# A change to a kernel

A Trainium2 kernel in Tile. Each change is traced through the code before it is run; then its result is given, and at the end why.

## The inputs

From the reference program:

~~~python
D_MODEL = 1024
BATCH = 1
SEQ = 512
DEPTH = 2
HEAD_DIM = 64
CHUNK = 64
FOX_HEADS = 4
FOX_BLOCK = 128
GLA_HEADS = 4
GLA_LOWRANK = 16
GLA_TAU = 16.0
RET_HEADS = 4
ROPE_THETA = 10000.0
SSD_HEADS = 8
SSD_GROUPS = 2
SSD_STATE = 64
SSD_CONV = 4
SSD_INNER = SSD_HEADS * HEAD_DIM
SSD_CONV_CH = SSD_INNER + 2 * SSD_GROUPS * SSD_STATE
FOX_W = FOX_HEADS * HEAD_DIM
GLA_W = GLA_HEADS * HEAD_DIM
RET_W = RET_HEADS * HEAD_DIM
N_BRANCH = 4
FFN_HIDDEN = ((8 * D_MODEL + 3 * 256 - 1) // (3 * 256)) * 256
NORM_EPS = 1e-6
IN_SPLITS = (FOX_W, FOX_W, FOX_W, FOX_HEADS,
             GLA_W, GLA_W, GLA_W, GLA_LOWRANK, GLA_W,
             RET_W, RET_W, RET_W, RET_W,
             SSD_INNER, SSD_CONV_CH, SSD_HEADS,
             N_BRANCH * D_MODEL)
N_IN = sum(IN_SPLITS)
kernel_name = 'hybrid_fox_gla_ret_ssd_trunk'
~~~

The reference program's inputs, by name, type and shape:

~~~text
x: float32 [1, 512, 1024]
positions: int32 [1, 512]
ln1: float32 [2, 1024]
ln2: float32 [2, 1024]
w_in: float32 [2, 1024, 8220]
fox_bf: float32 [2, 4]
fox_qn: float32 [2, 64]
fox_kn: float32 [2, 64]
gla_w2: float32 [2, 16, 256]
gla_b: float32 [2, 256]
gla_norm: float32 [2, 64]
ret_norm: float32 [2, 64]
ssd_conv_w: float32 [2, 4, 768]
ssd_conv_b: float32 [2, 768]
ssd_dt_bias: float32 [2, 8]
ssd_a_log: float32 [2, 8]
ssd_d: float32 [2, 8]
ssd_norm: float32 [2, 512]
w_up_a: float32 [2, 256, 1024]
w_up_b: float32 [2, 256, 1024]
w_up_c: float32 [2, 256, 1024]
w_up_d: float32 [2, 512, 1024]
w_out: float32 [2, 1024, 1024]
w_ffn_in: float32 [2, 1024, 5632]
w_ffn_out: float32 [2, 2816, 1024]
~~~

## The kernel

This version passes the check below. Parts that the changes do not touch are left out, as marked.

~~~python
import math
from contextlib import ExitStack
import numpy as np
import concourse.bass as bass
import concourse.tile as tile
from concourse import mybir
from concourse._compat import with_exitstack
F32 = mybir.dt.float32
F32R = mybir.dt.float32r
I32 = mybir.dt.int32
AF = mybir.ActivationFunctionType
ALU = mybir.AluOpType
AX = mybir.AxisListType
PSUM = bass.MemoryType.PSUM
P = 128
S = 512
D = 1024
KD = D // P
NB = S // P
FFN = 2816
NF = FFN // P
DEPTH = 2
NH = 4
EPS = 1e-6
BIG = -3.0e38
C_FQ, C_FK, C_FV, C_FF = 0, 256, 512, 768
C_GQ, C_GK, C_GV, C_GLR, C_GR = 772, 1028, 1284, 1540, 1556
C_RQ, C_RK, C_RV, C_RG = 1812, 2068, 2324, 2580
C_Z, C_X, C_DT, C_G = 2836, 3348, 4116, 4124
SLAB = 8
AHEAD = 2
WARM = 11
TILE = 5.2
LAG = 1
PACE = (4.5, 5.0, 5.0, 7.5)
WIDE = 256 + 28
PARTS = (6, 6, 6, 4)
PLAIN = 2
FRONT = 26 * 8 + 24 + 2 * 16 + 32 * 8 + 80 + 64 + 2 * PLAIN * KD
BLOCKS = FRONT + NF * KD
TOKEN = (10, 11, 12, 25, 26, 41, 42)
SLABS = DEPTH * BLOCKS // SLAB
HK = KD // 2
H = S // 2
QUADS = DEPTH * (NF - PLAIN) // 2 * 4
LOGG = np.log(1.0 - 2.0 ** (-5.0 - np.arange(NH, dtype=np.float64)))
def _const_parts():
    i = np.arange(P)
    same = (i[:, None] // 64) == (i[None, :] // 64)
    up = (i[:, None] <= i[None, :]).astype(np.float64)
    perm = np.zeros((P, P))
    for m in range(P):
        if m % 64 < 32:
            perm[m + 32, m] = -1.0
        else:
            perm[m - 32, m] = 1.0
    dret = np.zeros((P, NH, P))
    rel = i[None, :] - i[:, None]
    for h in range(NH):
        dret[:, h, :] = np.where(rel >= 0, np.exp(np.maximum(rel, 0) * LOGG[h]), 0.0) * 0.125
    qdec = np.zeros((P, 2, P))
    for j in range(2):
        for half in range(2):
            qdec[64 * half:64 * half + 64, j, :] = np.exp((i + 1.0) * LOGG[2 * j + half])[None, :]
    kdec = np.exp((P - 1.0 - i)[:, None] * LOGG[None, :]) * 0.125
    inv = (10000.0 ** (-np.arange(32) / 32.0))[i % 32][:, None]
    sgn = np.repeat(np.array([-1.0] * 4 + [1.0] * 8)[None, :], P, 0)
    one = np.ones((P, 1))
    exact = [
        ("uo", np.concatenate([up, np.ones((P, P))], 1)),
        ("lst", (i[:, None] > i[None, :]).astype(np.float64)),
        ("bones", same.astype(np.float64)),
        ("ubd", up * same),
        ("perm", perm),
        ("sel8", ((i[:, None] % 8 == np.arange(8)[None]) & (i[:, None] < 64)).astype(np.float64)),
        ("sel4", ((i[:, None] % 4 == np.arange(4)[None]) & (i[:, None] % 32 < 16) & (i[:, None] < 64)).astype(np.float64)),
    ]
    return exact, [
        ("ident", np.eye(P)),
        ("dret", dret.reshape(P, -1)),
        ("qdec", qdec.reshape(P, -1)),
        ("kdec", kdec),
        ("inv", inv),
        ("sgn", sgn),
        ("blk8", (i[:, None] // 8 == np.arange(4)[None]).astype(np.float64)),
        ("blk4", (i[:, None] // 4 == np.arange(4)[None]).astype(np.float64)),
        ("eps", one * EPS),
        ("one", one),
        ("hpi", one * (math.pi / 2)),
    ]
def _layout(parts):
    off, at = {}, 0
    for n, w in parts:
        off[n] = (at, w)
        at += w
    return off, at
EXACT_OFF, EXACT_N = _layout([(n, a.shape[1]) for n, a in _const_parts()[0]])
CONST_OFF, CONST_N = _layout([(n, a.shape[1]) for n, a in _const_parts()[1]])
PAR_OFF, PAR_N = _layout([
    ("ln1", 8), ("ln2", 8), ("fqn", 1), ("fkn", 1), ("gn", 1), ("rn", 1), ("sn", 4),
    ("cw", 24), ("cb", 6), ("dsk", 4), ("b12", 12), ("alog", 8), ("w2", 256),
])
def _bits8(v):
    m, e = math.frexp(v)
    return math.ldexp(math.floor(m * 256) / 256, e)
def _two_pi_parts():
    r, out = 2 * math.pi, []
    for _ in range(3):
        c = _bits8(r)
        out.append(c)
        r -= c
    return out + [float(np.float32(r))]
@with_exitstack
def trunk(ctx: ExitStack, tc: tile.TileContext, keys, qkeys, xin, pos, wst, wsq, par, ext, cst, out):
    nc = tc.nc
    V, A, G, T = nc.vector, nc.scalar, nc.gpsimd, nc.tensor
    cp = ctx.enter_context(tc.tile_pool(name="cp", bufs=1))
    gap = [ctx.enter_context(tc.tile_pool(name="gap0", bufs=1))]
    wp = ctx.enter_context(tc.tile_pool(name="wp", bufs=3))
    gap.append(ctx.enter_context(tc.tile_pool(name="gap1", bufs=1)))
    bp = ctx.enter_context(tc.tile_pool(name="bp", bufs=1))
    np_ = ctx.enter_context(tc.tile_pool(name="np", bufs=4))
    sp = ctx.enter_context(tc.tile_pool(name="sp", bufs=3))
    pm = ctx.enter_context(tc.tile_pool(name="pm", bufs=4, space=PSUM))
    px = ctx.enter_context(tc.tile_pool(name="px", bufs=4, space=PSUM))
    uid = [0]
    def nm(s):
        uid[0] += 1
        return f"{s}{uid[0]}"
    def pad(pool, n):
        pool.tile([P, n // 4], F32, tag=nm("pad"), name=nm("pad"))
    def piece(tag, shift=0):
        t = wp.tile([P, SLAB * P + 64], F32R, tag=tag, name=nm(tag))
        return t[:, shift:shift + SLAB * P]
    pools = {}
    def phase(**bufs):
        if not pools:
            for g, n in zip(gap, (64, 256)):
                if n:
                    pad(g, n)
        st = ExitStack()
        pad(st.enter_context(tc.tile_pool(name=nm("gap"), bufs=1)), 128 if "fp" in bufs else 64)
        for n, b in bufs.items():
            pools[n] = st.enter_context(tc.tile_pool(name=nm(n), bufs=b, reuse_waits="tile"))
        return st
    def mixers():
        return phase(gp=2, vp=2, bd=1, tp=33)
    def TT(dtype=F32):
        return pools["tp"].tile([P, S], dtype, tag="t", name=nm("t"))
    def NT(dtype=F32):
        return np_.tile([P, S], dtype, tag="n", name=nm("n"))
    def FT(shape, dtype=F32):
        return pools["fp"].tile(shape, dtype, tag="f", name=nm("f"))
    def MM():
        return pm.tile([P, S], F32, tag="mm", name=nm("mm"))
    def MX():
        return px.tile([P, S], F32, tag="mx", name=nm("mx"))
    def SM(shape, tag, bufs=None):
        return sp.tile(shape, F32, tag=tag, name=nm(tag), bufs=bufs)
    def chunked(ap, n=NB):
        return ap.rearrange("p (c t) -> p c t", c=n)
    def mm(o, l, r, start, stop):
        T.matmul(o, lhsT=l, rhs=r, start=start, stop=stop, skip_group_check=True)
    def mm3(o, l, r, start, stop):
        (lh, ll), (rh, rl) = l, r
        mm(o, lh, rh, start, False)
        mm(o, lh, rl, False, False)
        mm(o, ll, rh, False, stop)
    def mm2(o, l, r, start, stop):
        pairs = [(a, r) for a in l] if isinstance(l, tuple) else [(l, b) for b in r]
        for i, (a, b) in enumerate(pairs):
            mm(o, a, b, start and i == 0, stop and i == 1)
    def split(src, hi, lo):
        A.copy(out=hi, in_=src)
        V.tensor_tensor(out=lo, in0=src, in1=hi.bitcast(F32), op=ALU.subtract)
        return hi, lo
    def split_tile(t):
        return split(t, TT(F32R), TT(F32R))
    def split_small(t, shape, tag):
        return split(t, sp.tile(shape, F32R, tag=tag + "h", name=nm(tag), bufs=1), sp.tile(shape, F32R, tag=tag + "l", name=nm(tag), bufs=1))
    seen = {"set": None, "last": None}
    def order(a, b):
        tc.add_manual_dep(a.ins, b.ins.name, mybir.DependencyInfo(mybir.DependencyClass.NoSync, mybir.DependencyReason.DATA), reason="table")
    def act(out, in_, func, **kw):
        want = {AF.Ln: "natural_log_exp_and_others", AF.Exp: "natural_log_exp_and_others", AF.Silu: "silu_and_others", AF.Sin: "silu_and_others", AF.Sigmoid: "sigmoid_and_others"}.get(func)
        pre = None
        if want and want != seen["set"]:
            pre = A.preload_act_table_set(want)
            if seen["last"] is not None:
                order(pre, seen["last"])
            seen["set"] = want
            seen["pre"] = pre
        i = A.activation(out=out, in_=in_, func=func, **kw)
        if want:
            order(i, seen["pre"])
            seen["last"] = i
        return i
    raw, ready = [], []
    cap = [SLABS]
    def load():
        n = len(raw)
        if n < SLABS:
            t = wp.tile([P, SLAB * P], F32, tag="wr", name=nm("wr"), bufs=2)
            for h in halves(n):
                nc.sync.dma_start(out=t[:, h], in_=wst[n][:, h])
            raw.append(t)
    def halves(n):
        w = SLAB * P
        return [slice(0, w // 2), slice(w // 2, w)] if n < 2 else [slice(0, w)]
    def convert():
        n = len(ready)
        if n < SLABS:
            far = n % (BLOCKS // SLAB) in TOKEN
            hi, lo = (piece("wh", 16), piece("wl", 48)) if far else (piece("wh"), piece("wl"))
            for h in halves(n):
                split(raw[n][:, h], hi[:, h], lo[:, h])
            ready.append((hi, lo))
            raw[n] = None
    def ahead(n):
        while len(ready) < min(SLABS, cap[0], n):
            if len(raw) == len(ready):
                load()
            convert()
    def block(*key, width=1):
        n = len(keys)
        if n % SLAB == 0:
            ahead(n // SLAB + AHEAD)
            if n // SLAB:
                ready[n // SLAB - 1] = None
        for i in range(width):
            keys.append(key[:-1] + (key[-1] + i * P,))
        i = n % SLAB
        hi, lo = ready[n // SLAB]
        sl = slice(i * P, (i + width) * P)
        return hi[:, sl], lo[:, sl]
    def wide(l, k):
        if k % 3 == 0:
            n = len(keys)
            assert n % SLAB == 0
            ahead(n // SLAB + AHEAD)
            keys.extend([("wide", l, k, 0)] * SLAB)
        hi, lo = ready[len(keys) // SLAB - 1]
        assert (len(keys) // SLAB - 1) % (BLOCKS // SLAB) in TOKEN
        sl = slice((k % 3) * WIDE, (k % 3 + 1) * WIDE)
        return hi[:, sl], lo[:, sl]
    scope = mixers()
    x = cp.tile([P, KD, S], F32, name="x")
    pr = cp.tile([P, DEPTH, PAR_N], F32, name="pr")
# ... lines 249 to 257 left out
    cs = cp.tile([P, CONST_N], F32, name="cs")
    cr = cp.tile([P, EXACT_N], F32R, name="cr")
    posi = []
    def constants():
        for o in range(0, EXACT_N, S):
            w = min(S, EXACT_N - o)
            t = TT()
            nc.scalar.dma_start(out=t[:, :w], in_=ext[:, o:o + w])
            G.tensor_copy(out=cr[:, o:o + w], in_=t[:, :w])
        nc.scalar.dma_start(out=cs, in_=cst)
        posi.append(TT(I32))
        nc.scalar.dma_start(out=posi[0], in_=pos)
        nc.scalar.dma_start(out=pr[:, 1:], in_=par[:, 1:])
    warm = TT()
    G.memset(warm, 0.0)
    wps = MM()
    for _ in range(WARM):
        mm(wps[:, :P], warm[:, :P], warm[:, :P], True, True)
    def C(n):
        o, w = CONST_OFF[n]
        return cs[:, o:o + w]
    def R(n):
        o, w = EXACT_OFF[n]
        return cr[:, o:o + w]
    ident = C("ident")
    lst, bones, ubd, perm, uo = (R(n) for n in ("lst", "bones", "ubd", "perm", "uo"))
    sel8 = R("sel8").rearrange("p (g r) -> p r g", g=2)
    sel4 = R("sel4")
    U, ones = uo[:, :P], uo[:, P:2 * P]
    Uf = U.bitcast(F32)
    dret = C("dret").rearrange("p (h t) -> p h t", h=NH)
    qdec = C("qdec").rearrange("p (h t) -> p h t", h=2)
    kdec = C("kdec")
    eps, one, hpi = C("eps"), C("one"), C("hpi")
    cosT = cp.tile([P, S], F32, name="cosT")
    sinT = cp.tile([P, S], F32, name="sinT")
    def rotary():
        ang = TT()
        V.tensor_copy(out=ang, in_=posi.pop())
        V.tensor_scalar(out=ang, in0=ang, scalar1=C("inv"), scalar2=None, op0=ALU.mult)
        n = TT()
        V.tensor_scalar(out=n, in0=ang, scalar1=1.0 / (2 * math.pi), scalar2=12582912.0, op0=ALU.mult, op1=ALU.add)
        V.tensor_scalar(out=n, in0=n, scalar1=-12582912.0, scalar2=None, op0=ALU.add)
        for c in _two_pi_parts():
            V.scalar_tensor_tensor(out=ang, in0=n, scalar=-c, in1=ang, op0=ALU.mult, op1=ALU.add)
        V.tensor_scalar(out=ang, in0=ang, scalar1=3.1415925, scalar2=-3.1415925, op0=ALU.min, op1=ALU.max)
        act(out=sinT, in_=ang, func=AF.Sin)
        act(out=n, in_=ang, func=AF.Abs)
        act(out=cosT, in_=n, func=AF.Sin, scale=-1.0, bias=hpi)
    def newton(r, total, width, a=None):
        a = TT() if a is None else a
        V.scalar_tensor_tensor(out=a, in0=total, scalar=width * EPS, in1=r, op0=ALU.add, op1=ALU.mult)
        V.scalar_tensor_tensor(out=a, in0=a, scalar=-0.5 / width, in1=r, op0=ALU.mult, op1=ALU.mult)
        V.scalar_tensor_tensor(out=r, in0=a, scalar=1.5, in1=r, op0=ALU.add, op1=ALU.mult)
    def rstd_of(total, width):
        r = NT()
        act(out=r, in_=total, func=AF.Ln, scale=1.0 / width, bias=eps)
        act(out=r, in_=r, func=AF.Exp, scale=-0.5)
        newton(r, total, width, NT())
        return r
    class Norm:
        def __init__(self, gain, shift=0):
            self.gain = gain
            self.hi, self.lo = (self.room(t, shift) for t in ("xh", "xl"))
            self.part = []
        def room(self, tag, shift):
            t = bp.tile([P, KD * S + P // 2], F32R, tag=tag, name=nm(tag))
            return t[:, shift:shift + KD * S].rearrange("p (k s) -> p k s", k=KD)
        def __getitem__(self, k):
            return self.hi[:, k], self.lo[:, k]
        def feed(self, k, squares=True):
            g = self.gain[:, k:k + 1]
            act(out=self.hi[:, k], in_=x[:, k], func=AF.Copy, scale=g)
            V.scalar_tensor_tensor(out=self.lo[:, k], in0=x[:, k], scalar=g, in1=self.hi[:, k].bitcast(F32), op0=ALU.mult, op1=ALU.subtract)
            if squares:
                self.square(k)
        def square(self, k):
            last = k == KD - 1
            sq = NT()
            act(out=sq, in_=x[:, k], func=AF.Square)
            if k < 2:
                self.part.append(sq)
            else:
                e = G if k % 2 else V
                e.tensor_tensor(out=self.part[k % 2], in0=self.part[k % 2], in1=sq, op=ALU.add)
            if last:
                V.tensor_tensor(out=self.part[0], in0=self.part[0], in1=self.part[1], op=ALU.add)
                self.sum = self.part[0]
        def rstd(self, tokens=False):
            ps = MM()
            mm2(ps, ones, split(self.sum, NT(F32R), NT(F32R)), True, True)
            if tokens:
                pt = MM()
# ... lines 351 to 353 left out
            if tokens:
                self.rt = SM([P, NB], "rt", 1)
                act(out=self.rt, in_=pt[:, :NB], func=AF.Ln, scale=1.0 / D, bias=eps)
                act(out=self.rt, in_=self.rt, func=AF.Exp, scale=-0.5)
                newton(self.rt, pt[:, :NB], D, SM([P, NB], "rta", 1))
    def group(name, l, cols, src, nk, hook=None):
        ps = [MX() for _ in cols]
        for k in range(nk):
            if hook and k == 4:
                hook()
            for i, c in enumerate(cols):
                mm3(ps[i], block(name, l, k, c), src[k], k == 0, k == nk - 1)
        return ps
    def proj(name, l, c, src, nk):
        ps = MM()
        for k in range(nk):
            mm3(ps, block(name, l, k, c), src[k], k == 0, k == nk - 1)
        return ps
    def layer(l, n1, scope):
        sbd = pools["bd"].tile([P, 7, 2, P], F32, name=nm("sbd"))
# ... lines 374 to 376 left out
        def PR(n):
            o, w = PAR_OFF[n]
            return pr[:, l, o:o + w]
        fill = []
        owed = [0.0]
        def pull(us):
            owed[0] += us
            while owed[0] > 0 and fill:
                cost, f = fill.pop(0)
                f()
                owed[0] -= cost
        def drain(gen, us):
            for want in gen:
                pull(us * (1 if want is None else want))
        def mix(a, b):
            n = max(len(a), len(b))
            return [t for i in range(n) for l_ in (a, b) for t in l_[i:i + 1]]
        xs = [None] * 6
        sz = [None] * 4
        cw, cb = PR("cw"), PR("cb")
        def conv(i, src):
            c = TT()
            V.tensor_scalar(out=c, in0=src, scalar1=cw[:, 18 + i:19 + i], scalar2=cb[:, i:i + 1], op0=ALU.mult, op1=ALU.add)
            for d in (1, 2, 3):
                kk = 3 - d
                V.scalar_tensor_tensor(out=c[:, d:], in0=src[:, :S - d], scalar=cw[:, kk * 6 + i:kk * 6 + i + 1], in1=c[:, d:], op0=ALU.mult, op1=ALU.add)
            act(out=c, in_=c, func=AF.Silu)
            xs[i] = c
        def scaled(ps, scale=None):
            t = TT()
            if scale is None:
                V.tensor_tensor(out=t, in0=ps, in1=n1.r, op=ALU.mult)
            else:
                V.scalar_tensor_tensor(out=t, in0=ps, scalar=scale, in1=n1.r, op0=ALU.mult, op1=ALU.mult)
            return t
        def first():
            for k in range(KD):
                n1.square(k)
            constants()
# ... lines 416 to 426 left out
        def keep(dst, i, c, scale=None):
            def go():
                dst[i] = scaled(proj("w_in", l, c, n1, KD), scale)
            return TILE, go
        def tokmajor(dst, c, stacked=False):
            st = {}
            def go(half):
                def f():
                    if half == 0:
                        if not stacked:
                            dst.append(vp.tile([P, NB, 256], F32, tag="v", name=nm("v")))
# ... lines 438 to 460 left out
        gv = [vp.tile([P, NB, 256], F32, tag="v", name=nm("v"))]
# ... lines 462 to 469 left out
        for tb in range(NB):
# ... lines 471 to 473 left out
            act(out=gv[0][:, tb], in_=pw[tb][:, :256], func=AF.Copy, scale=rt)
        sg = C("sgn").unsqueeze(1).broadcast_to([P, NB, 12])
        V.tensor_tensor(out=v12, in0=v12, in1=sg, op=ALU.mult)
        e12 = SM([P, NB, 12], "e12", 1)
        act(out=e12, in_=v12, func=AF.Abs)
        act(out=e12, in_=e12, func=AF.Exp, scale=-1.0)
        z12 = SM([P, NB, 12], "z12", 1)
        V.tensor_scalar(out=z12, in0=e12, scalar1=2.0, scalar2=None, op0=ALU.add)
        V.reciprocal(out=z12, in_=z12)
        V.tensor_tensor(out=z12, in0=z12, in1=e12, op=ALU.mult)
        V.tensor_tensor(out=e12, in0=z12, in1=z12, op=ALU.mult)
        acc = SM([P, NB, 12], "acc12", 1)
        V.tensor_scalar(out=acc, in0=e12, scalar1=2.0 / 17, scalar2=None, op0=ALU.mult)
        for d in (15, 13, 11, 9, 7, 5, 3):
            V.scalar_tensor_tensor(out=acc, in0=acc, scalar=2.0 / d, in1=e12, op0=ALU.add, op1=ALU.mult)
        V.scalar_tensor_tensor(out=acc, in0=acc, scalar=2.0, in1=z12, op0=ALU.add, op1=ALU.mult)
        s12 = SM([P, NB, 12], "s12", 1)
        V.scalar_tensor_tensor(out=s12, in0=v12, scalar=0.0, in1=acc, op0=ALU.max, op1=ALU.add)
        lf = SM([P, NB, 4], "lf", 1)
        V.tensor_scalar(out=lf, in0=s12[:, :, :4], scalar1=-1.0, scalar2=None, op0=ALU.mult)
        dt = s12[:, :, 4:]
        ea = SM([P, 8], "ea", 1)
        act(out=ea, in_=PR("alog"), func=AF.Exp)
        dta = SM([P, NB, 8], "dta", 1)
        V.scalar_tensor_tensor(out=dta, in0=dt, scalar=-1.0, in1=ea.unsqueeze(1).broadcast_to([P, NB, 8]), op0=ALU.mult, op1=ALU.mult)
        glrT = sp.tile([96, S], F32R, tag="glrT", name=nm("glrT"), bufs=1)
        G.memset(glrT.bitcast(F32), 1.0)
        w2 = sp.tile([96, 256], F32R, tag="w2", name=nm("w2"), bufs=1)
        A.copy(out=w2, in_=PR("w2")[:96])
        V.tensor_tensor(out=w2[64:], in0=PR("w2")[64:96], in1=w2[64:].bitcast(F32), op=ALU.subtract)
        ps = MX()
        for tb in range(NB):
            T.transpose(ps[:16, tb * P:(tb + 1) * P], glr[:, tb], ident)
        A.copy(out=glrT[:16], in_=ps[:16])
        V.tensor_tensor(out=glrT[32:48], in0=ps[:16], in1=glrT[:16].bitcast(F32), op=ALU.subtract)
        A.copy(out=glrT[64:80], in_=ps[:16])
        lfp = SM([P, NB, 4], "lfp", 1)
        V.memset(lfp[:, 0], 0.0)
        for tb in range(1, NB):
            V.tensor_tensor(out=lfp[:, tb], in0=lfp[:, tb - 1], in1=lf[:, tb - 1], op=ALU.add)
        dts = split_small(dta, [P, NB, 8], "dts")
        def stacked_rows(ps, n, blocks):
            t, r = TT(), TT(F32R)
            if n < 32:
                V.memset(t[:32], 0.0)
            V.tensor_tensor(out=chunked(t[:n]), in0=ps[:n, :P].unsqueeze(1).broadcast_to([n, NB, P]), in1=C(blocks)[:n].unsqueeze(2).broadcast_to([n, NB, P]), op=ALU.mult)
            G.memset(r[64:].bitcast(F32), 0.0)
            A.copy(out=r[:32], in_=t[:32])
            V.tensor_tensor(out=r[32:64], in0=t[:32], in1=r[:32].bitcast(F32), op=ALU.subtract)
            return r
        def headnorm(pos_, gain, gates_, res):
            sq = []
            for po in pos_:
                t = TT()
                act(out=t, in_=po, func=AF.Square)
                sq.append(split_tile(t))
            yield
            pn, r = [], []
            for q in sq:
                ps = MX()
                mm2(ps, bones, q, True, True)
                pn.append(ps)
            yield
            for ps in pn:
                t = TT()
                act(out=t, in_=ps, func=AF.Ln, scale=1.0 / 64, bias=eps)
                r.append(t)
            for j, t in enumerate(r):
                act(out=t, in_=t, func=AF.Exp, scale=-0.5)
                newton(t, pn[j], 64)
                V.scalar_tensor_tensor(out=t, in0=pos_[j], scalar=gain, in1=t, op0=ALU.mult, op1=ALU.mult)
# ... lines 545 to 547 left out
        def ssd():
            Bt, Ct = xs[4], xs[5]
            pw = MX()
            dflat = tuple(t.rearrange("p c h -> p (c h)") for t in dts)
            mm2(pw[:, :32], lst, dflat, True, True)
            mm2(pw[:, 32:64], ones, dflat, True, True)
            wend = SM([P, NB, 8], "wend", 1)
            act(out=wend.rearrange("p c h -> p (c h)"), in_=pw[:, :32], func=AF.Exp)
            dec = SM([P, NB, 4], "dec", 1)
            ptot = pw[:, 32:64].rearrange("p (c g r) -> p c g r", c=NB, g=2)
            for g in range(2):
                act(out=dec[64 * g:64 * g + 64], in_=ptot[64 * g:64 * g + 64, :, g], func=AF.Exp)
            cbm = []
            pcb = [MX(), MX()]
            for c in range(NB):
                ts = slice(c * P, (c + 1) * P)
                for g in range(2):
                    gs = slice(64 * g, 64 * g + 64)
                    mm(pcb[g][:, ts], Bt[gs, ts], Ct[gs, ts], True, True)
            for ps in pcb:
                t = TT()
                V.tensor_tensor(out=chunked(t), in0=chunked(ps), in1=Uf.unsqueeze(1).broadcast_to([P, NB, P]), op=ALU.mult)
                cbm.append(t)
            yield
            ps = MX()
            for c in range(NB):
                T.transpose(ps[:, c * P:(c + 1) * P], Bt[:, c * P:(c + 1) * P], ident)
            btok = TT()
            A.copy(out=btok, in_=ps)
            ps = MX()
            mm(ps[:32, :P], dta.rearrange("p c h -> p (c h)"), Uf, True, True)
            rows = stacked_rows(ps, 32, "blk8")
            sel = TT(F32R)
            G.tensor_copy(out=sel.rearrange("p (r g n) -> p r g n", r=4, g=2), in_=sel8.unsqueeze(3).broadcast_to([P, 4, 2, 64]))
            xdt, xdw = [], []
            for c in range(NB):
                ps = MX()
                for i in range(4):
                    T.transpose(ps[:, i * P:(i + 1) * P], xs[i][:, c * P:(c + 1) * P], ident)
                t = TT()
                V.tensor_tensor(out=chunked(t, 8), in0=chunked(ps, 8), in1=dt[:, c].unsqueeze(2).broadcast_to([P, 8, 64]), op=ALU.mult)
                xdt.append(t)
                if c < NB - 1:
                    w = TT()
                    G.tensor_tensor(out=chunked(w, 8), in0=chunked(t, 8), in1=wend[:, c].unsqueeze(2).broadcast_to([P, 8, 64]), op=ALU.mult)
                    xdw.append(w)
                if c % 2:
                    yield
            hst = [None] * NB
            hp = [TT(), TT()]
            prev = None
            for c in range(NB - 1):
                ps = MX()
                for g in range(2):
                    gs = slice(64 * g, 64 * g + 64)
                    mm(ps[gs, :256], btok[:, c * P + 64 * g:c * P + 64 * g + 64], xdw[c][:, g * 256:(g + 1) * 256], True, True)
                t = hp[c // 2][:, (c % 2) * 256:(c % 2 + 1) * 256]
                if prev is None:
                    V.tensor_copy(out=t, in_=ps[:, :256])
                else:
                    V.tensor_tensor(out=chunked(t, 4), in0=chunked(prev, 4), in1=dec[:, c].unsqueeze(2).broadcast_to([P, 4, 64]), op=ALU.mult)
                    V.tensor_tensor(out=t, in0=t, in1=ps[:, :256], op=ALU.add)
                prev = t
                hst[c + 1] = t
            ce = []
            for r in range(4):
                ps = MX()
                mm(ps[:, P:], sel[:, r * P:(r + 1) * P], rows[:, P:], True, True)
                t = TT()
                act(out=t[:, P:], in_=ps[:, P:], func=AF.Exp)
                G.tensor_tensor(out=t[:, P:], in0=t[:, P:], in1=Ct[:, P:], op=ALU.mult)
                ce.append(t)
                if r % 2:
                    yield
            for i in range(4):
                yd[i] = TT()
            def spread(hf, g):
                us = []
                for cc in range(2):
                    c = 2 * hf + cc
                    u = []
                    for e, src in zip((V, G), dts):
                        t = TT(F32R)
                        e.tensor_tensor(out=chunked(t), in0=Uf.unsqueeze(1).broadcast_to([P, 4, P]), in1=src[:, c, 4 * g:4 * g + 4].bitcast(F32).unsqueeze(2).broadcast_to([P, 4, P]), op=ALU.mult)
                        u.append(t)
                    us.append(tuple(u))
                return us
            def decays(hf, g, us):
                ms = []
                for cc in range(2):
                    c = 2 * hf + cc
                    ps = MX()
                    mm2(ps, lst, us[cc], True, True)
                    t = TT()
                    act(out=t, in_=ps, func=AF.Exp)
                    V.tensor_tensor(out=chunked(t), in0=chunked(t), in1=cbm[g][:, c * P:(c + 1) * P].unsqueeze(1).broadcast_to([P, 4, P]), op=ALU.mult)
                    ms.append(t)
                return ms
            def output(hf, g, ms):
                gs = slice(64 * g, 64 * g + 64)
                po = MX()
                pv = po.rearrange("p (i c t) -> p i c t", i=2, c=2)
                cells = [(cc, ii, hh) for cc in range(2) for ii in range(2) for hh in range(2)]
                def out_of(cc, ii, hh):
                    return pv[64 * hh:64 * hh + 64, ii, cc]
                for cc, ii, hh in cells:
                    r = 2 * ii + hh
                    hd = 4 * g + r
                    mm(out_of(cc, ii, hh), xdt[2 * hf + cc][:, hd * 64:(hd + 1) * 64], ms[cc][:, r * P:(r + 1) * P], cc == 0 and ii == 0, False)
                cells = [x for x in cells if 2 * hf + x[0] > 0]
                for cc, ii, hh in cells:
                    r = 2 * ii + hh
                    c = 2 * hf + cc
                    mm(out_of(cc, ii, hh), hst[c][gs, r * 64:(r + 1) * 64], ce[r][gs, c * P:(c + 1) * P], False, (cc, ii) == cells[-1][:2])
                for ii in range(2):
                    i = 2 * g + ii
                    ts = slice(hf * 256, hf * 256 + 256)
                    V.scalar_tensor_tensor(out=yd[i][:, ts], in0=xs[i][:, ts], scalar=PR("dsk")[:, i:i + 1], in1=po[:, ii * 256:(ii + 1) * 256], op0=ALU.mult, op1=ALU.add)
            units = [(hf, g) for hf in range(2) for g in range(2)]
            us = spread(*units[0])
            ms = None
            for n in range(5):
                nxt = decays(*units[n], us) if n < 4 else None
                if n < 3:
                    us = spread(*units[n + 1])
                yield
                if n:
                    output(*units[n - 1], ms)
                ms = nxt
            for i in range(4):
                G.tensor_tensor(out=yd[i], in0=yd[i], in1=sz[i], op=ALU.mult)
            yield
            tot = []
            for g in range(2):
                sq = []
                for ii in range(2):
                    t = TT()
                    act(out=t, in_=yd[2 * g + ii], func=AF.Square)
                    sq.append(t)
                V.tensor_tensor(out=sq[0], in0=sq[0], in1=sq[1], op=ALU.add)
                tot.append(split_tile(sq[0]))
            yield
            pn = []
            for g in range(2):
                ps = MX()
                mm2(ps, ones, tot[g], True, True)
                pn.append(ps)
            yield
# ... lines 696 to 704 left out
        def gla():
# ... lines 706 to 716 left out
            for t in la:
                act(out=t, in_=t, func=AF.Exp, scale=-1.0)
            for h_, t in enumerate(la):
                act(out=t, in_=t, func=AF.Ln, bias=one)
                V.scalar_tensor_tensor(out=t, in0=pl[h_], scalar=0.0, in1=t, op0=ALU.min, op1=ALU.subtract)
                la[h_] = t
            yield 2
            qd, ki, ke, dcs = [], [], [], []
            for j in range(2):
# ... lines 726 to 729 left out
                e = TT()
                act(out=e, in_=ps, func=AF.Exp, scale=1.0 / 16)
                G.tensor_tensor(out=gq[j], in0=gq[j], in1=e, op=ALU.mult)
                en = TT()
                act(out=en, in_=ps, func=AF.Exp, scale=-1.0 / 16)
                V.tensor_tensor(out=en, in0=gk[j], in1=en, op=ALU.mult)
                bl = SM([P, 8], "bl", 2)
                p8 = ps.rearrange("p (n t) -> p n t", n=8)
                V.tensor_copy(out=bl, in_=p8[:, :, 63])
                dc = SM([P, 8], "dc", 2)
                act(out=dc, in_=bl, func=AF.Exp, scale=1.0 / 16)
                V.tensor_tensor(out=e.rearrange("p (n t) -> p n t", n=8), in0=bl.unsqueeze(2).broadcast_to([P, 8, 64]), in1=p8, op=ALU.subtract)
                act(out=e, in_=e, func=AF.Exp, scale=1.0 / 16)
                G.tensor_tensor(out=e, in0=gk[j], in1=e, op=ALU.mult)
                qd.append(gq[j])
# ... lines 745 to 749 left out
            for j in range(2):
                pa = [MX(), MX()]
                for tb in range(NB):
                    ts = slice(tb * P, (tb + 1) * P)
                    for half in range(2):
                        hs = slice(64 * half, 64 * half + 64)
                        mm(pa[half][:, ts], ki[j][hs, ts], qd[j][hs, ts], True, True)
                for half, ps in enumerate(pa):
                    t = TT()
                    tv, pv = chunked(t), chunked(ps)
                    G.memset(tv[:64, :, 64:], 0.0)
                    A.copy(out=tv[:64, :, :64], in_=pv[:64, :, :64])
# ... lines 762 to 795 left out
            pos_ = [MX(), MX()]
            for j, po in enumerate(pos_):
                for tb in range(NB):
                    ts = slice(tb * P, (tb + 1) * P)
                    for half in range(2):
                        hd = 2 * j + half
                        mm(po[64 * half:64 * half + 64, ts], gv[0][:, tb, hd * 64:(hd + 1) * 64], at[j, half][:, ts], tb == 0, False)
            for j, po in enumerate(pos_):
                for n in range(1, 8):
                    mm(po[:, n * 64:(n + 1) * 64], sbd[:, n - 1, j], qd[j][:, n * 64:(n + 1) * 64], False, n == 7)
# ... lines 806 to 809 left out
        def ret():
# ... lines 811 to 813 left out
            for t in sr:
                ps = MX()
                mm2(ps, perm, t, True, True)
                pp.append(ps)
            yield
            for ps, t in zip(pp, rq + rk):
                u = TT()
                V.tensor_tensor(out=u, in0=ps, in1=sinT, op=ALU.mult)
# ... lines 822 to 825 left out
            for j in range(2):
                t = TT()
                G.tensor_tensor(out=chunked(t), in0=chunked(rq[j]), in1=qdec[:, j].unsqueeze(1).broadcast_to([P, NB, P]), op=ALU.mult)
                qd.append(t)
            ms = {}
            for j in range(2):
                pa = [MX(), MX()]
                for tb in range(NB):
                    ts = slice(tb * P, (tb + 1) * P)
                    for half in range(2):
                        hs = slice(64 * half, 64 * half + 64)
                        mm(pa[half][:, ts], rk[j][hs, ts], rq[j][hs, ts], True, True)
                for half, ps in enumerate(pa):
                    t = TT()
                    V.tensor_tensor(out=chunked(t), in0=chunked(ps), in1=dret[:, 2 * j + half].unsqueeze(1).broadcast_to([P, NB, P]), op=ALU.mult)
                    ms[j, half] = t
                yield
            kt = []
            for j in range(2):
# ... lines 845 to 847 left out
                t = TT()
                V.tensor_tensor(out=t.rearrange("p (c h n) -> p c h n", c=NB, h=2), in0=ps.rearrange("p (c h n) -> p c h n", c=NB, h=2), in1=kdec[:, 2 * j:2 * j + 2].unsqueeze(1).unsqueeze(3).broadcast_to([P, NB, 2, 64]), op=ALU.mult)
                kt.append(t)
            yield
# ... lines 852 to 867 left out
            pos_ = [MX(), MX()]
            for j, po in enumerate(pos_):
                for c in range(NB):
                    ts = slice(c * P, (c + 1) * P)
                    for half in range(2):
                        hd = 2 * j + half
                        mm(po[64 * half:64 * half + 64, ts], rv[0][:, c, hd * 64:(hd + 1) * 64], ms[j, half][:, ts], c == 0, False)
            for j, po in enumerate(pos_):
                for c in range(1, NB):
                    ts = slice(c * P, (c + 1) * P)
# ... lines 878 to 883 left out
        def fox_squares():
            for t in fq + fk:
                u = TT()
                act(out=u, in_=t, func=AF.Square)
                fsq.append(split_tile(u))
        cq = SM([P, 16], "cq", 1)
        frows = []
        def fox_sums():
            ps = MX()
            mm(ps[:, :16], Uf, lf.rearrange("p c h -> p (c h)"), True, False)
            mm(ps[:, :16], ones.bitcast(F32), lfp.rearrange("p c h -> p (c h)"), False, True)
            V.tensor_copy(out=cq, in_=ps[:, :16])
        def fox_rows():
            ps = MX()
            T.transpose(ps[:16, :P], cq, ident)
            frows.append(stacked_rows(ps, 16, "blk4"))
        def fox():
            rows = frows.pop()
# ... lines 902 to 908 left out
            for q in fsq:
                ps = MX()
                mm2(ps, bones, q, True, True)
                pn.append(ps)
            rs_ = []
            for ps in pn:
                u = TT()
                act(out=u, in_=ps, func=AF.Ln, scale=1.0 / 64, bias=eps)
                rs_.append(u)
            for i, u in enumerate(rs_):
                act(out=u, in_=u, func=AF.Exp, scale=-0.5)
                newton(u, pn[i], 64)
                V.scalar_tensor_tensor(out=qk[i], in0=qk[i], scalar=g8 if i < 2 else PR("fkn"), in1=u, op0=ALU.mult, op1=ALU.mult)
            yield 2
            stk = {}
            def stack(j, half):
# ... lines 925 to 933 left out
                ps = MX()
                mm(ps, sel4[:, hd:hd + 1].broadcast_to([P, P]), rows, True, True)
                ck = TT()
                A.copy(out=ck, in_=ps)
                stk[hd] = (q2, kh, kl, ck)
            def score(j, half, qb):
                hd = 2 * j + half
                hs = slice(64 * half, 64 * half + 64)
                W = (qb + 1) * P
# ... lines 943 to 951 left out
                rs = SM([P, 1], "frs", 4)
                act(out=z[:, :W], in_=z[:, :W], func=AF.Exp, bias=mx, accum_out=rs)
                V.reciprocal(out=rs, in_=rs)
                V.tensor_scalar(out=z[:, :W], in0=z[:, :W], scalar1=rs, scalar2=None, op0=ALU.mult)
                return z
            def value(hd, runs, zs, po):
# ... lines 958 to 964 left out
                hi, lo = TT(F32R), TT(F32R)
                split(ps[:, :W], hi[:, :W], lo[:, :W])
                for (kb, q0), o in zip(runs, at):
                    q1 = 2 * (q0 // 2) + 2
                    n = (q1 - q0) * P
# ... lines 970 to 973 left out
            def finish(hd, po, t):
                hs = slice(64 * (hd % 2), 64 * (hd % 2) + 64)
                u = TT()
                A.copy(out=u[:64], in_=po[64:])
                V.tensor_tensor(out=t[hs], in0=po[:64], in1=u[:64], op=ALU.add)
                if hd % 2:
                    ya[hd // 2] = split_tile(t)
# ... lines 981 to 1010 left out
        def silus(cols):
            tiles = []
            gates["r"] = tiles
            def go(i, c):
                def f():
                    tiles.append(scaled(proj("w_in", l, c, n1, KD)))
                    if i == len(cols) - 1:
                        for t in tiles:
                            act(out=t, in_=t, func=AF.Silu)
                return f
            return [(TILE, go(i, c)) for i, c in enumerate(cols)]
        def gate_quad(b, q):
            st = {}
            def go(i):
                def f():
                    if i == 0:
                        st["t"] = gp.tile([P, 4, S], F32, tag="g", name=nm("g"))
                        gates.setdefault(b, []).append(st["t"])
                    ps = proj("w_in", l, C_G + b * D + (4 * q + i) * P, n1, KD)
                    V.tensor_tensor(out=st["t"][:, i], in0=ps, in1=n1.r, op=ALU.mult)
                    if i == 3:
                        act(out=st["t"], in_=st["t"], func=AF.Sigmoid)
                return f
            return [(TILE, go(i)) for i in range(4)]
        def ups(b, ys_, name, quad, first, last):
            def go(d):
                def f():
                    ps = MM()
                    for k, y in enumerate(ys_):
                        mm3(ps, block(name, l, k, d * P), y, k == 0, k == len(ys_) - 1)
                    sgm = gates[b][quad][:, d % 4]
# ... lines 1042 to 1051 left out
        def up_of(b, q):
            ys_, name = {0: (ya, "w_up_a"), 1: (yb, "w_up_b"), 2: (yc, "w_up_c"), 3: (yd, "w_up_d")}[b]
            return ups(b, ys_, name, q, b == 3, b == 0)
# ... lines 1055 to 1070 left out
        def resid(ps, d, norm):
            V.tensor_tensor(out=x[:, d], in0=ps, in1=x[:, d], op=ALU.add)
            if norm is not None:
                norm.feed(d)
        m = merged
        for i, ps in enumerate(group("w_out", l, [P * d for d in range(4)], m, KD)):
            resid(ps, i, n2)
        for d in range(4, KD):
# ... lines 1079 to 1086 left out
        tb_ = {n: tuple(pools["tq"].tile([P, HK, H], F32R, tag=n + h, name=nm(n + h)) for h in "hl") for n in ("t1", "t2", "t3")}
# ... lines 1088 to 1091 left out
        def sums():
# ... lines 1093 to 1100 left out
            def make(n, f):
                t = FT([P, HK, H])
                for i in range(2):
                    a, b = f(i)
                    V.tensor_tensor(out=t[:, 2 * i:2 * i + 2], in0=a, in1=b, op=ALU.subtract)
                split(t, *tb_[n])
                return t
            t1 = make("t1", lambda i: (xg[i][:, :, two], xg[i][:, :, one_]))
# ... lines 1109 to 1111 left out
        RIGHT = {1: "b11", 2: "b21", 3: "b22", 4: "t4", 5: "t1", 6: "t2", 7: "t3"}
        LATE = (1, 2, 4)
        OF = {1: "11", 2: "12", 4: "22"}
        def strassen(units):
            n = len(units)
            st = [{} for _ in units]
            stream = [(0, 1), (0, 2)]
            for u in range(n):
# ... lines 1120 to 1125 left out
            def load(u):
                for q, (dk, dm) in (("11", (0, 0)), ("12", (HK, 0)), ("21", (0, 1)), ("22", (HK, 1))):
                    if q == "22":
                        t = wp.tile([P, SLAB * P], F32, tag="wr", name=nm("wr"), bufs=2)
                    else:
                        t = pools["rp"].tile([P, SLAB * P], F32, tag="rq", name=nm("rq"))
                    j = len(qkeys) // SLAB
                    for base in (0, FFN):
                        qkeys.extend([("w_ffn_in", l, k + dk, base + (units[u] + dm) * P) for k in range(HK)])
                    nc.sync.dma_start(out=t, in_=wsq[j])
                    st[u][q] = t, j
            def sub(o, a, b, op=ALU.subtract):
                V.tensor_tensor(out=o, in0=a, in1=b, op=op)
                return o
            def LT():
                return pools["lp"].tile([P, SLAB * P], F32R, tag="l", name=nm("l"))
            def early(u, p):
                t, j = st[u][OF[p]]
                lo = piece("wl", 32)
                A.activation(out=lo, in_=t, func=AF.Copy, scale=-1.0)
                G.dma_start(out=lo, in_=wsq[j], accum_op=ALU.add)
                st[u]["lo", p] = lo
            def prep(u, p):
# ... lines 1149 to 1155 left out
                if p == 6:
                    s1 = wp.tile([P, SLAB * P], F32, tag="wr", name=nm("wr"), bufs=2)
                    s["s1"] = sub(s1, a21, a22, ALU.add)
                    sub(a21, a11, a21)
                    sub(a11, s1, a11)
                    s[p] = split(a11, hi, LT())
                    if u + 1 < len(units):
                        load(u + 1)
                    return
                if p == 3:
                    sub(a12, a12, a11)
                t = {5: s["s1"], 7: a21, 3: a12}[p]
                s[p] = split(t, hi, LT())
            done_ = {"early": 0, "prep": 0}
            def upto(what, n, f, want):
                while done_[what] < min(n, len(stream)):
                    u, p = stream[done_[what]]
                    done_[what] += 1
                    if want(p):
                        f(u, p)
            def begin(i):
                if i < 0:
                    if not done_["early"]:
                        load(0)
                    upto("early", -i, early, lambda p: p in LATE)
                    return
                upto("prep", i + 3, prep, lambda p: True)
                upto("early", i + 6, early, lambda p: p in LATE)
            def product(u, p):
                s = st[u]
                hi, lo = s.pop(p)
                if p in (1, 2, 5):
                    s["abc"[(1, 2, 5).index(p)]] = [MM(), MM()] if p == 1 else [MX(), MX()]
                bank = s["b" if p == 2 else "c" if p in (3, 5) else "a"]
                rh, rl = tb_[RIGHT[p]]
                for g in range(2):
                    for k in range(HK):
                        sl = slice((HK * g + k) * P, (HK * g + k + 1) * P)
                        mm3(bank[g][:, :H], (hi[:, sl], lo[:, sl]), (rh[:, k], rl[:, k]), p in (1, 2, 5) and k == 0, k == HK - 1)
            def collect(u, p, have):
                s = st[u]
                left, right = slice(0, H), slice(H, S)
                def copy(n):
                    for g in range(2):
                        s[n, g] = pools["ep"].tile([P, H], F32, tag="e", name=nm("e"))
                        A.copy(out=s[n, g], in_=s["a"][g][:, :H])
                def plus(n, bank, i, cols):
                    for g in range(2):
                        V.tensor_tensor(out=s["t"][g][:, i, cols], in0=s[bank][g][:, :H], in1=s.pop((n, g)), op=ALU.add)
# ... lines 1205 to 1218 left out
            def run():
                for i, (u, p) in enumerate(stream):
                    begin(i)
                    if i >= len(stream) - 2:
                        ahead(len(keys) // SLAB + AHEAD - len(stream) + 1 + i)
                    product(u, p)
                    collect(u, p, None)
                assert done_["prep"] == len(stream)
            return begin, run
        acts = []
        def swiglu(a, u):
            V.tensor_tensor(out=a, in0=a, in1=n2.r.unsqueeze(1).broadcast_to([P, 2, S]), op=ALU.mult)
            act(out=a, in_=a, func=AF.Silu)
            V.tensor_tensor(out=a, in0=a, in1=u, op=ALU.mult)
            hi, lo = split(a, FT([P, 2, S], F32R), FT([P, 2, S], F32R))
            acts.extend((hi[:, i], lo[:, i]) for i in range(2))
        def ready_for(n):
            m = PLAIN if n == 0 else sum(PARTS[:n])
            return strassen(list(range(m, sum(PARTS[:n + 1]), 2)))
        nn = None
        begin, run = ready_for(0)
        def hook():
            sums()
            begin(-2)
# ... lines 1243 to 1249 left out
        V.tensor_tensor(out=a, in0=a, in1=u, op=ALU.mult)
        hi, lo = split(a, FT([P, 2, S], F32R), FT([P, 2, S], F32R))
        acts.extend((hi[:, i], lo[:, i]) for i in range(2))
        for part, n in enumerate(PARTS):
# ... lines 1254 to 1260 left out
            def done(ps, d):
                t = FT([P, 2, S])[:, 0]
                V.tensor_tensor(out=t, in0=ps, in1=n2.r, op=ALU.mult)
                V.tensor_tensor(out=x[:, d], in0=x[:, d], in1=t, op=ALU.add)
                if end and not last:
                    nn.feed(d)
                elif end:
                    nc.sync.dma_start(out=out[:, d], in_=x[:, d])
# ... lines 1269 to 1296 left out
def _params(inp):
    f = np.float32
    par = np.zeros((P, DEPTH, PAR_N), f)
    def put(l, n, a):
        o, w = PAR_OFF[n]
        par[:a.shape[0], l, o:o + w] = a
    def col(v):
        return v.reshape(-1, P).T
    for l in range(DEPTH):
        put(l, "ln1", col(inp["ln1"][l]))
        put(l, "ln2", col(inp["ln2"][l]))
        for n, s in (("fqn", "fox_qn"), ("fkn", "fox_kn"), ("gn", "gla_norm"), ("rn", "ret_norm")):
            put(l, n, np.tile(inp[s][l], 2)[:, None])
# ... lines 1310 to 1320 left out
def kernel(**inputs):
# ... lines 1322 to 1329 left out
    aps = {n: nc.dram_tensor(f"in_{n}_dram", list(s), t, kind="ExternalInput").ap() for n, (s, t) in shapes.items()}
    out = nc.dram_tensor("out_0_dram", [P, KD, S], F32, kind="ExternalOutput").ap()
# ... lines 1332 to 1358 left out
~~~

## The check

Each version is built for the chip and then run in the instruction-level simulator with its race detector on. The run must end, and the outputs must be finite and agree with the reference within bounds. A version can fail by a data race, a semaphore race, a deadlock, NaN or inf, wrong values, a read of memory that it has not written, or a refusal by the build. The simulator fills memory that was never written with NaN and refuses most reads of bytes that still belong to an earlier tile. Tile gives a tile its slot at its first write; tiles of one tag take their slots in the order in which the code first writes them, while other ready work may be reordered; a deadlock over slots is found when the kernel is built. The race detector takes semaphore waits and drains, with what follows from them, as order. Queue order serves between TensorE's matmuls and transposes, except in the row-tile case below; on another engine it does not order a compute instruction's write after an earlier compute instruction's read, whatever the distance. It also counts as data races, when nothing orders them, two engines on one PSUM bank and 32-partition quadrant, reads included; two matmuls from different row tiles of one tiling mode into one bank and quadrant; and two Pool instructions in which different Q7 cores both read or both write the same 16 partitions, the cores being counted from each operand's start partition. A wait on an engine's compute instruction covers its earlier compute instructions. Most reads of SBUF or PSUM bytes last written under another tensor's name are refused, padding included.

## Change 1, to the kernel above

~~~diff
--- before.py
+++ after.py
@@ -73,6 +73,7 @@
         ("ubd", up * same),
         ("perm", perm),
         ("sel8", ((i[:, None] % 8 == np.arange(8)[None]) & (i[:, None] < 64)).astype(np.float64)),
+        ("selc", ((i[:, None] % 32 // 4 == np.arange(8)[None]) & (i[:, None] < 64)).astype(np.float64)),
         ("sel4", ((i[:, None] % 4 == np.arange(4)[None]) & (i[:, None] % 32 < 16) & (i[:, None] < 64)).astype(np.float64)),
     ]
     return exact, [
@@ -83,6 +84,7 @@
         ("inv", inv),
         ("sgn", sgn),
         ("blk8", (i[:, None] // 8 == np.arange(4)[None]).astype(np.float64)),
+        ("blkc", np.where(i < 64, 1.0, -1.0)[:, None] * (i[:, None] % 4 == np.arange(4)[None])),
         ("blk4", (i[:, None] // 4 == np.arange(4)[None]).astype(np.float64)),
         ("eps", one * EPS),
         ("one", one),
@@ -282,7 +284,7 @@
     ident = C("ident")
     lst, bones, ubd, perm, uo = (R(n) for n in ("lst", "bones", "ubd", "perm", "uo"))
     sel8 = R("sel8").rearrange("p (g r) -> p r g", g=2)
-    sel4 = R("sel4")
+    sel4, selc = R("sel4"), R("selc")
     U, ones = uo[:, :P], uo[:, P:2 * P]
     Uf = U.bitcast(F32)
     dret = C("dret").rearrange("p (h t) -> p h t", h=NH)
@@ -512,12 +514,15 @@
         for tb in range(1, NB):
             V.tensor_tensor(out=lfp[:, tb], in0=lfp[:, tb - 1], in1=lf[:, tb - 1], op=ALU.add)
         dts = split_small(dta, [P, NB, 8], "dts")
-        def stacked_rows(ps, n, blocks):
+        def stacked_rows(ps, n, blocks, low=None):
             t, r = TT(), TT(F32R)
             if n < 32:
                 V.memset(t[:32], 0.0)
             V.tensor_tensor(out=chunked(t[:n]), in0=ps[:n, :P].unsqueeze(1).broadcast_to([n, NB, P]), in1=C(blocks)[:n].unsqueeze(2).broadcast_to([n, NB, P]), op=ALU.mult)
-            G.memset(r[64:].bitcast(F32), 0.0)
+            if low is None:
+                G.memset(r[64:].bitcast(F32), 0.0)
+            else:
+                G.tensor_copy(out=chunked(r[64:]), in_=C(low)[64:].unsqueeze(2).broadcast_to([64, NB, P]))
             A.copy(out=r[:32], in_=t[:32])
             V.tensor_tensor(out=r[32:64], in0=t[:32], in1=r[:32].bitcast(F32), op=ALU.subtract)
             return r
@@ -577,6 +582,15 @@
             ps = MX()
             mm(ps[:32, :P], dta.rearrange("p c h -> p (c h)"), Uf, True, True)
             rows = stacked_rows(ps, 32, "blk8")
+            heads = stacked_rows(ps, 32, "blkc", "blkc")
+            ch, cl = (sp.tile([32, P], F32R, tag=n, name=nm(n), bufs=1) for n in ("csh", "csl"))
+            split(ps[:32, :P], ch, cl)
+            pick = [TT(F32R), TT(F32R)]
+            for n, t in enumerate(pick):
+                part = selc[:, 4 * n:4 * n + 4]
+                G.tensor_copy(out=chunked(t[:64]), in_=part[:64].bitcast(F32).unsqueeze(2).broadcast_to([64, NB, P]))
+                for e, a, b in ((V, 64, ch), (G, 96, cl)):
+                    e.tensor_tensor(out=chunked(t[a:a + 32]), in0=part[:32].bitcast(F32).unsqueeze(2).broadcast_to([32, NB, P]), in1=b.bitcast(F32).unsqueeze(1).broadcast_to([32, NB, P]), op=ALU.mult)
             sel = TT(F32R)
             G.tensor_copy(out=sel.rearrange("p (r g n) -> p r g n", r=4, g=2), in_=sel8.unsqueeze(3).broadcast_to([P, 4, 2, 64]))
             xdt, xdw = [], []
@@ -621,26 +635,16 @@
                     yield
             for i in range(4):
                 yd[i] = TT()
-            def spread(hf, g):
-                us = []
-                for cc in range(2):
-                    c = 2 * hf + cc
-                    u = []
-                    for e, src in zip((V, G), dts):
-                        t = TT(F32R)
-                        e.tensor_tensor(out=chunked(t), in0=Uf.unsqueeze(1).broadcast_to([P, 4, P]), in1=src[:, c, 4 * g:4 * g + 4].bitcast(F32).unsqueeze(2).broadcast_to([P, 4, P]), op=ALU.mult)
-                        u.append(t)
-                    us.append(tuple(u))
-                return us
-            def decays(hf, g, us):
+            def decays(hf, g):
                 ms = []
                 for cc in range(2):
                     c = 2 * hf + cc
                     ps = MX()
-                    mm2(ps, lst, us[cc], True, True)
+                    n = 2 * c + g
+                    mm(ps, pick[n // 4][:, n % 4 * P:n % 4 * P + P], heads, True, True)
                     t = TT()
                     act(out=t, in_=ps, func=AF.Exp)
-                    V.tensor_tensor(out=chunked(t), in0=chunked(t), in1=cbm[g][:, c * P:(c + 1) * P].unsqueeze(1).broadcast_to([P, 4, P]), op=ALU.mult)
+                    V.scalar_tensor_tensor(out=chunked(t), in0=chunked(t), scalar=1.0, in1=cbm[g][:, c * P:(c + 1) * P].unsqueeze(1).broadcast_to([P, 4, P]), op0=ALU.min, op1=ALU.mult)
                     ms.append(t)
                 return ms
             def output(hf, g, ms):
@@ -664,12 +668,9 @@
                     ts = slice(hf * 256, hf * 256 + 256)
                     V.scalar_tensor_tensor(out=yd[i][:, ts], in0=xs[i][:, ts], scalar=PR("dsk")[:, i:i + 1], in1=po[:, ii * 256:(ii + 1) * 256], op0=ALU.mult, op1=ALU.add)
             units = [(hf, g) for hf in range(2) for g in range(2)]
-            us = spread(*units[0])
             ms = None
             for n in range(5):
-                nxt = decays(*units[n], us) if n < 4 else None
-                if n < 3:
-                    us = spread(*units[n + 1])
+                nxt = decays(*units[n]) if n < 4 else None
                 yield
                 if n:
                     output(*units[n - 1], ms)
~~~

### Trace

1. Hunks in order.
- `exact` gains `selc`, 8 columns: `cr` grows by 8, and `sel4` moves by 8 columns.
- The constants gain `blkc`, 4 columns: `cs` grows by 4.
- `selc = R("selc")` is a new float32r view of `cr`.
- `stacked_rows` gains `low`; a GpSimd copy fills `r[64:]` in place of the memset.
- `ssd` gains `heads` (two tiles of tag "t"), `ch` and `cl` (pool `sp`, [32, 128]), two `pick` tiles of tag "t", and further reads of the MX tile `ps`.
- `spread` is removed; `decays` does one matmul of `pick` with `heads`, and a `min`/`mult` replaces the `mult`.
- The unit loop loses `us`.

2. Constants. EXACT_N was 256 + 4·128 + 8 + 4 = 780 and becomes 788. `constants()` loops o = 0 (w = 512) and o = 512 (w = 276), so `selc` at columns 776..783 is written under `cr` on the second trip. `cs` is loaded whole by `dma_start(out=cs, in_=cst)`. The lines of `kernel` that shape `ext` and `cst` are left out.

3. Contents of `ps`. `mm(ps[:32, :P], dta..., Uf, True, True)` gives row m = 8c + h and column t holding cs[m, t], the sum of `dta` over tokens up to t in chunk c. Only `ps[:32, :P]` is written, and both new readers, `stacked_rows` and `split(ps[:32, :P], ch, cl)`, read exactly that. ScalarE and VectorE both read this bank in quadrant 0; Tile serializes two engines on one bank within a tensor, which closes the collision question.

4. `heads`. With `blkc`, t[m, (r, j)] = cs[m, j]·(m%4 == r). Rows 0..31 take hi, rows 32..63 take lo, rows 64..127 take −(p%4 == r). All 128 partitions are written: `r[:32]`, `r[32:64]`, `r[64:]`. The GpSimd copy reads `C(low)[64:]` and writes `r[64:]`, both starting at 64; its values 0 and −1 are exact in float32r.

5. `pick`. Rows 0..63 hold selc[k, n] = (k%32//4 == n). With m = 8c + 4g + r, m//4 = 2c + g, which is the `n = 2 * c + g` of `decays`. Rows 64..95 hold sel[m, n]·hi(cs[m, s]), rows 96..127 the same with lo. Writes cover [:64], [64:96], [96:128] over all 512 columns. A product of 0 or 1 with an already rounded value stays exact.

6. Operand legality. In both `tensor_tensor` calls `part[:32]` and `ch`/`cl` start at partition 0, so the rule on equal start partitions of SBUF inputs holds. The VectorE output starts at 64 over 32 partitions, a quadrant start, and the Trainium skill's model of held instructions in "VectorE: DVE Perf Modes" treats an output quadrant apart from the input quadrant. The GpSimd one reads 0..31 and writes 96..127; whether the builder refuses a Pool partition shift, the Trainium skill does not say. Both outputs are SBUF, so GpSimd touches no PSUM.

7. Algebra of the product. out[s, (r, t)] = (hi + lo)[m, t] − (hi + lo)[m, s] with m = 4n + r, since row 64 + m has (64 + m)%4 = m%4 and likewise 96 + m. The old form summed `dta[k]` over s < k ≤ t, the same for t ≥ s. Indices: (hf, g) = (0,0) gives n = 0, 2; (0,1) gives 1, 3; (1,0) gives 4, 6; (1,1) gives 5, 7, the last reading `pick[1][:, 384:512]`. All lie within 512 columns, one bank, start and stop set.

8. Above the diagonal. For t < s the old sum was empty, exp gave 1. Now the exponent is the positive sum of dt·exp(alog) over up to 127 tokens. Can it pass about 88.7 and give inf? The drawn values of `alog` and the dt bias are not printed. If it does, the clamp `op0=ALU.min` with 1.0 comes before `op1=ALU.mult` with the masked `cbm`, so inf becomes 1 and then 0; no inf·0 arises. An inf would still stand in `t` between the two instructions, and the check names NaN or inf among the failures. This stays possible, dependent on data.

9. Pool neighbours, the new concern. The check counts as a race two Pool instructions in which different Q7 cores read the same 16 partitions, cores counted from each operand's start partition. Per trip of the `pick` loop, `G.tensor_copy` reads `part[:64]` from partition 0 and `G.tensor_tensor` reads `part[:32]` from partition 0: cores 0 and 1 serve partitions 0..31 in both, so these agree. `cl` is always read from 0. Writes to `t[:64]` and `t[96:128]` are disjoint. The `sel` copy reads `sel8` from 0.

10. The `C("blkc")[64:]` read. Counted from its start, cores 0..3 read partitions 64..127 of those four columns. Does another Pool instruction read partitions 64..127 from another start? `C(blocks)[:n]` is read on VectorE; `qdec` on GpSimd is read from partition 0, where cores 4..7 serve partitions 64..127, so that pair needs an order. The next layer's identical copy has the same cores. Slot reuse: earlier holders of a "t" slot written by GpSimd from partition 0 meet the new writes from 64 or 96, but Tile gives a slot only after the release that depends on all accessors of the earlier tile, which orders the two.

11. Slots of `tp`, 33. New long-lived tiles: `heads` and two `pick`, held from the start of `ssd` to the last `decays`, plus one brief `t`. Removed: up to 4 `us` tiles, 8 when two units overlapped. At the `ce` stage `ssd` holds xs 6, sz 4, cbm 2, xdt 4, hp 2, rows, sel, ce 4 and now 3 more, 27; `btok` and `xdw` are released by then. In the unit loop: xs 4, sz 4, cbm 2, xdt 4, hp 2, ce 4, yd up to 4, ms up to 4, plus 3, 31, where the old loop had 4 or more `us` tiles in place of the 3. The filler tiles pulled at each yield are left out, so the total cannot be formed; the early phase rises by 3, the loop peak falls.

12. Space and PSUM slots. `csh` and `csl` add 512 bytes each per partition, constants 48 bytes; the total cannot be formed from the printed lines. `ps` is held for a few more reads, none of which waits on a later MX tile; `pcb` and the transpose bank are read out earlier in code order.

13. Removed waits. `spread` read `dts` and `Uf` only; `dts` keeps its reader `dflat`. The new matmul depends on tiles with three writers each, tracked by Tile. Precision: cancellation of two hi+lo sums leaves an error near the split residue times |cs|, small in the exponent.

14. Weighing. No fault is certain on the printed lines. Possible ones, by order met: a refusal of the Pool shift or lack of space at build, a slot deadlock from three more early tiles, a transient inf from the unmasked exp. The riskiest new access is the exp above the diagonal, closed for the output by `scalar=1.0 ... op0=ALU.min, op1=ALU.mult`. The forecast is a pass, with moderate confidence.

Verdict before the run: it passes the check (chance of passing: 57 in 100).

### Result

The version produced NaN or inf.

~~~text
NonfiniteError: dt.float32@mx208_1128_set:[[512, 128], [1, 512]]_acted has 3670 nonfinite elements, 5.5999755859375%
~~~

## Trying a fix

Step 8 names it. `mx208` is the [128, 512] bank that `decays` fills, "acted" its `AF.Exp`; 3670 of 65536 elements, 5.6%, overflow above the diagonal, before `ALU.min` can act. The repair must bound the exponent at 0 ahead of the exp.

~~~diff
--- before.py
+++ after.py
@@ -644,6 +644,7 @@
                     mm(ps, pick[n // 4][:, n % 4 * P:n % 4 * P + P], heads, True, True)
                     t = TT()
-                    act(out=t, in_=ps, func=AF.Exp)
-                    V.scalar_tensor_tensor(out=chunked(t), in0=chunked(t), scalar=1.0, in1=cbm[g][:, c * P:(c + 1) * P].unsqueeze(1).broadcast_to([P, 4, P]), op0=ALU.min, op1=ALU.mult)
+                    V.tensor_scalar(out=t, in0=ps, scalar1=0.0, scalar2=None, op0=ALU.min)
+                    act(out=t, in_=t, func=AF.Exp)
+                    V.tensor_tensor(out=chunked(t), in0=chunked(t), in1=cbm[g][:, c * P:(c + 1) * P].unsqueeze(1).broadcast_to([P, 4, P]), op=ALU.mult)
                     ms.append(t)
                 return ms
~~~

Every exponent is at most 0 before `AF.Exp`, so its result is at most about 1, and `cbm` still zeroes the entries above the diagonal. On and below the diagonal the true exponent is never positive, so nothing valid is lost. No tile or slot is added, and VectorE frees the bank alone. What remains is a hidden second fault: a Pool race later on, or cancellation between long `hi` and `lo` sums exceeding the bounds. A pass is likely. Chance of passing: 82 in 100.

The patched version passed the check.

The run confirms that bounding the exponent at 0 before `AF.Exp` removes the nonfinite result and that no second fault was behind it in this check; it was not run on a chip. The patch cures the fault: no inf is formed. It gives up the fused `min` and `mult` for one more VectorE instruction per block, and VectorE now reads the bank in place of ScalarE. `pick`, `heads` and the single matmul stay.

## Why change 1 failed

The deciding rule comes from the message: a nonfinite activation result ends the run where it is formed, before a later clamp or mask is reached. In the kernel before the change, `lst` times the `Uf` product summed only over s < k ≤ t, so every cell with t < s held 0 and the same Exp gave 1.

By the code, the clamp to 1.0 and the masked `cbm` would turn inf into 0, so likely only the checker objects; not run on a chip.

The trace in hindsight. Step 8 found the place: "An inf would still stand in `t` between the two instructions". It then left it as "possible, dependent on data". Step 14 named this exp the riskiest new access, yet called it "closed for the output by `scalar=1.0 ... op0=ALU.min, op1=ALU.mult`". That assumed that only final outputs must be finite, though step 8 had itself noted that the check names NaN or inf among the failures. Step 8 gave the threshold but never worked out what reaches it: 88.7 over 127 tokens needs a mean dt·exp(alog) of only 0.7, and the added clamp itself showed that large exponents were expected.

The other faults that step 14 listed did not occur: the version was built and ran, and the patched version keeps the GpSimd write to `t[96:128]`, `heads` and `pick`. Step 11 overcounts by one at the `ce` stage: `Bt` has no printed reader after its transposes, so by the printed lines 26, not 27. It also says that `heads` and `pick` are held from the start of `ssd`; they are made only after its first `yield`.

To carry over. When a masked sum before an Exp is replaced by a difference of cumulative sums, work out the sign and the overflow threshold of the exponent in the cells that the mask used to zero. A clamp placed after the Exp does not keep the activation result finite; check that it stands before.
